# A change to a kernel

A Trainium2 kernel in raw Bass. Each change is traced through the code before it is run; then its result is given, and at the end why.

## The inputs

From the reference program:

~~~python
D_MODEL = 1024
BATCH = 1
SEQ = 2048
DEPTH = 1
DEC_BATCH = 8
DEC_SEQ = 8
PAST_LEN = 16384
PAGE_SIZE = 128
N_META = 16
HEAD_DIM = 64
ATT_HEADS = D_MODEL // HEAD_DIM
KV_HEADS = ATT_HEADS // 4
GQA_GROUP = ATT_HEADS // KV_HEADS
ATT_WIDTH = ATT_HEADS * HEAD_DIM
KV_WIDTH = KV_HEADS * HEAD_DIM
WINDOW = 128
ATT_SCALE = HEAD_DIM ** -0.5
ML_HEADS = 4
ML_WIDTH = D_MODEL
ML_DHEAD = ML_WIDTH // ML_HEADS
CHUNK = 128
ROPE_THETA = 10000.0
RMS_EPS = 1e-6
IN_WIDTHS = (ATT_WIDTH, KV_WIDTH, KV_WIDTH, ATT_WIDTH, ML_WIDTH, ML_WIDTH, ML_WIDTH, ML_WIDTH, ML_WIDTH, ML_HEADS, ML_HEADS, D_MODEL, D_MODEL)
N_IN = sum(IN_WIDTHS)
F_GATE_OFF = sum(IN_WIDTHS[:10])
kernel_name = "hybrid_swa_sink_mlstm_gated_merge_step"
_drawn_inputs = setup_inputs
def setup_inputs(seed: int = 0) -> dict:
    key = jax.random.key(seed)
    ks = jax.random.split(key, 20)
    f32 = jnp.float32
    x_prompt = jax.random.normal(ks[0], (BATCH, SEQ, D_MODEL), f32)
    x_sample = jax.random.normal(ks[1], (DEC_BATCH, DEC_SEQ, D_MODEL), f32)
    cache_win_k = jax.random.normal(ks[2], (DEPTH, DEC_BATCH, WINDOW, KV_HEADS, HEAD_DIM), f32)
    cache_win_v = jax.random.normal(ks[3], (DEPTH, DEC_BATCH, WINDOW, KV_HEADS, HEAD_DIM), f32)
    cache_meta_k = jax.random.normal(ks[4], (DEPTH, DEC_BATCH, N_META, KV_HEADS, HEAD_DIM), f32)
    cache_meta_v = jax.random.normal(ks[5], (DEPTH, DEC_BATCH, N_META, KV_HEADS, HEAD_DIM), f32)
    state_C = 0.05 * jax.random.normal(ks[6], (DEPTH, DEC_BATCH, ML_HEADS, ML_DHEAD, ML_DHEAD), f32)
    state_n = 0.1 * jnp.abs(jax.random.normal(ks[7], (DEPTH, DEC_BATCH, ML_HEADS, ML_DHEAD), f32))
    state_m = jax.random.normal(ks[8], (DEPTH, DEC_BATCH, ML_HEADS), f32)
    meta_tokens = jax.random.normal(ks[9], (N_META, D_MODEL), f32)
    g_pre = 1.0 + 0.05 * jax.random.normal(ks[10], (DEPTH, D_MODEL), f32)
    w_in = jax.random.normal(ks[11], (DEPTH, D_MODEL, N_IN), f32) * (D_MODEL ** -0.5)
    b_in = 0.02 * jax.random.normal(ks[12], (DEPTH, N_IN), f32)
    b_in = b_in.at[:, F_GATE_OFF:F_GATE_OFF + ML_HEADS].add(jnp.linspace(3.0, 6.0, ML_HEADS, dtype=f32))
    sinks = 0.5 * jax.random.normal(ks[13], (DEPTH, ATT_HEADS), f32)
    w_pa = jax.random.normal(ks[14], (DEPTH, ATT_WIDTH, D_MODEL), f32) * (ATT_WIDTH ** -0.5)
    w_pb = jax.random.normal(ks[15], (DEPTH, ML_WIDTH, D_MODEL), f32) * (ML_WIDTH ** -0.5)
    w_out = jax.random.normal(ks[16], (DEPTH, D_MODEL, D_MODEL), f32) * (D_MODEL ** -0.5)
    g_post = 1.0 + 0.05 * jax.random.normal(ks[17], (DEPTH, D_MODEL), f32)
    return {"x_prompt": x_prompt, "x_sample": x_sample,
            "cache_win_k": cache_win_k, "cache_win_v": cache_win_v,
            "cache_meta_k": cache_meta_k, "cache_meta_v": cache_meta_v,
            "state_C": state_C, "state_n": state_n, "state_m": state_m,
            "meta_tokens": meta_tokens, "g_pre": g_pre, "w_in": w_in, "b_in": b_in, "sinks": sinks,
            "w_pa": w_pa, "w_pb": w_pb, "w_out": w_out, "g_post": g_post}
def setup_inputs(seed=0):
    import zlib
    import numpy as np
    out = dict(_drawn_inputs(seed))
    spreads = {}
    factors = {'sinks': 8.0}
    for name, (base, spread) in spreads.items():
        noise = np.random.default_rng([zlib.crc32(name.encode()), seed]).standard_normal(out[name].shape)
        drawn = base * np.exp(spread * noise) if base else spread * noise
        out[name] = __import__('jax').numpy.asarray(drawn.astype(out[name].dtype))
    for name, factor in factors.items():
        out[name] = (out[name] * factor).astype(out[name].dtype)
    return out
~~~

## The kernel

This version passes the check below. Parts that the changes do not touch are left out, as marked.

~~~python
from contextlib import ExitStack
import numpy as np
import concourse.bass as bass
from concourse import mybir
F32 = mybir.dt.float32
F32R = mybir.dt.float32r
ACT = mybir.ActivationFunctionType
ALU = mybir.AluOpType
AX_X = mybir.AxisListType.X
P = 128
D = 1024
KT = D // P
SEQ = 2048
NMETA = 16
NB = 8
DT = 8
# ... lines 17 to 20 left out
KVH = 4
GRP = HEADS // KVH
HD = 64
HALF = HD // 2
MROWS = P // GRP
MH = 4
MD = 256
JD = MD // P
NPT = SEQ // P
NT = NPT + 1
# ... lines 31 to 47 left out
QZ_DIAG = JD * NB * DT + 2 * DT
# ... lines 49 to 60 left out
    chunks, ml, at = [], [], []
# ... lines 62 to 108 left out
        own = S0 + DT * b[:, None]
# ... lines 110 to 114 left out
        for row in range(P):
# ... lines 116 to 134 left out
def split_lo(eng, k, c, col):
    eng.wait_ge(k.stage_landed[stage_slot(k, c)], k.landed[c])
    eng.wait_ge(k.w_hi_ready, c + 1)
    eng.tensor_tensor(k.w_lo[:, :, col:col + P], staged(k, c), k.w_hi[:, :, col:col + P].bitcast(F32),
                      ALU.subtract).then_inc(k.w_lo_ready, 1)
def act_split_chunk(nc, k, c):
    nc.scalar.wait_ge(k.stage_landed[stage_slot(k, c)], k.landed[c])
    split_hi(nc, k, c, k.chunks[c][2])
def dve_split_chunk(nc, k, c):
    split_lo(nc.vector, k, c, k.chunks[c][2])
def load_chunk(eng, k, c):
    m, col, _ = k.chunks[c]
    former = [f for f in range(c) if stage_slot(k, f) == stage_slot(k, c)]
    if former:
        eng.wait_ge(k.w_hi_ready, former[-1] + 1)
        eng.wait_ge(k.w_lo_ready, former[-1] + 1)
    slot = staged(k, c)
    done = k.stage_landed[stage_slot(k, c)]
    if m == "kv":
        for i, cc in enumerate((C_KA, C_VA)):
            src = k.w_in[:, cc + col * HD:cc + (col + 1) * HD].rearrange("(t p) n -> p t n", p=P)
            eng.dma_start(slot[:, :, i * HD:(i + 1) * HD], src).then_inc(done, 16)
    else:
        eng.dma_start(slot, k.w_in[:, col:col + P].rearrange("(t p) n -> p t n", p=P)).then_inc(done, 16)
# ... lines 159 to 174 left out
def is_first(x, bound):
    return isinstance(x, int) and x < bound
# ... lines 177 to 184 left out
    src = k.h_t[tile] if isinstance(tile, int) else k.h_t[bass.ds(tile, 1)].rearrange("a p j n -> (a p) j n")
# ... lines 186 to 198 left out
def project(nc, out, hi, lo, k, col, n, between=None):
    for j in range(KT):
        if between is not None:
            between(j)
        nc.tensor.matmul(out, hi[:, j], k.w_hi[:, j, col:col + n], start=(j == 0), stop=False)
        nc.tensor.matmul(out, hi[:, j], k.w_lo[:, j, col:col + n], start=False, stop=False)
        last = nc.tensor.matmul(out, lo[:, j], k.w_hi[:, j, col:col + n], start=False, stop=(j == KT - 1))
    return last
def mlstm(nc, k):
    A, B, C = 0, 2 * MD, 4 * MD
    BASE = KVH * NT
    with ExitStack() as ctx:
        def sb(name, shape, dt=F32):
            return ctx.enter_context(nc.sbuf_tensor(name, shape, dt))
        def pb(name):
            return ctx.enter_context(nc.psum_tensor(name, [P, 512], F32))
        def sem(name):
            return k.sem(name)
# ... lines 217 to 223 left out
        to = sb("ml_to", [P, MD])
# ... lines 225 to 239 left out
        kwz = sb("ml_kwz", [P, NB, MD])
# ... lines 241 to 249 stand in the diff
        qat_ready, wlog_ready, wexp_ready = sem("qat_ready"), sem("wlog_ready"), sem("wexp_ready")
# ... lines 251 to 262 left out
        const_in, early_in = [sem("const_in0"), sem("const_in1")], sem("early_in")
# ... lines 264 to 284 left out
        def split_plan(h, t, part):
# ... lines 286 to 288 left out
            chunks = 10 if h + 1 < MH else 0
            return [((proj_a, proj_b, proj_c)[c // 4], NT * (h + 1), k.ML[h] + 10 + c)
                    for c in plan.get((t, part), ()) if c < chunks]
        def load_bias(eng, h):
            for i, c in enumerate((C_QM, C_KM, C_VM, C_OM, C_ZM)):
                eng.dma_start(bias[:, h % 2, i * MD:(i + 1) * MD],
                              k.b_in[0:1, c + h * MD:c + (h + 1) * MD].to_broadcast([P, MD])).then_inc(bias_in[h % 2], 16)
# ... lines 296 to 302 stand in the diff
                sp.dma_start(rows[:, n], k.rows_t[n:n + 1].to_broadcast([P, 2, P])).then_inc(rows_in[n], 16)
            def load_rows(n, u):
                sp.wait_ge(wlog_ready, n - 1)
                src = k.rows_t[n:n + 1] if isinstance(n, int) else k.rows_t[bass.ds(n, 1)]
                sp.dma_start(rows[:, u], src.to_broadcast([P, 2, P])).then_inc(rows_in[u], 16)
            def load_prep(unit):
                s, kt = unit // KH, unit % KH
                for half in range(2):
                    src = k.weights[s][half * LW + kt * P:half * LW + (kt + 1) * P]
# ... lines 312 to 399 left out
            sp.dma_start(y_dram(MH - 1, NPT), yt[:, last_n % 2]).then_inc(y_out[last_n % 2], 16)
# ... lines 401 to 404 left out
            sp.wait_ge(early_in, 32 * N_EARLY)
            sp.wait_ge(k.h_lo_ready, BASE + MH * NT + 1)
# ... lines 407 to 414 stand in the diff
                    act.wait_ge(s_done, n)
                    act.wait_ge(qat_ready, n)
                nc.scalar.activation(qkt[:, :, :], p_t[:, :].rearrange("p (j c) -> p j c", c=P),
# ... lines 418 to 495 left out
# ... lines 496 to 503 stand in the diff
                if not is_first(n, 1):
                    dve.wait_ge(qk_tr, n)
                    dve.wait_ge(kw_ready, n)
                V.tensor_tensor(qk[:, :], p_a[:, :], bias[:, h % 2, A:B], ALU.add).then_inc(qk_ready, 1)
            def evict_b(h, n, u):
                dve.wait_ge(proj_b, n + 1)
# ... lines 510 to 617 left out
        def _(pe):
# ... lines 619 to 631 left out
            def block_a(h, n, u, new, between=None):
                proj_ab(h, n, u, p_a, A, 2 * MD, proj_a, qk_ready, 4 if new else None, between)
            def block_b(h, n, u, new, between=None):
                proj_ab(h, n, u, p_b, B, 2 * MD, proj_b, vo_ready, 8 if new else None, between)
            def block_c(h, n, u, new, between=None):
                proj_ab(h, n, u, p_c, C, MD, proj_c, z_ready, 10 if new else None, between)
            def y_transposed(n):
                pe.wait_ge(y_ready, n + 1)
                pe.wait_ge(z_ready, n + 2)
# ... lines 641 to 648 stand in the diff
                last = isinstance(t, int) and t == NPT
                more = not (last and h == MH - 1)
# ... lines 651 to 667 left out
                if not is_first(n, 1):
                    pe.wait_ge(wqk_ready, n)
# ... lines 670 to 675 stand in the diff
                    if not is_first(n, 1):
# ... lines 677 to 695 left out
            def sample_rows(h, n, i):
# ... lines 697 to 704 left out
                for j in range(JD):
# ... lines 706 to 711 stand in the diff
# ... lines 712 to 745 left out
def attention(nc, k):
# ... lines 747 to 749 left out
    with ExitStack() as ctx:
        def sb(name, shape, dt=F32):
            return ctx.enter_context(nc.sbuf_tensor("at_" + name, shape, dt))
        def pb(name):
            return ctx.enter_context(nc.psum_tensor("at_bank_" + name, [P, 512], F32))
        def sem(name):
            return k.sem("at_" + name)
# ... lines 757 to 768 left out
        sink4 = sb("sink4", [GRP, KVH])
        sink = sb("sink", [P, HEADS])
        nsink = sb("nsink", [P, HEADS])
        sinks_s = sb("sinks_s", [P, 2, KVH])
        kwin = sb("kwin", [P, NB, KVH * HD])
        vwin = sb("vwin", [P, NB, KVH * HD])
# ... lines 775 to 791 left out
        headrow = sm[0:GRP, 0, 0:P]
# ... lines 793 to 799 left out
        pt = sb("pt", [P, GRP, 2 * P])
# ... lines 801 to 820 left out
        ig, fg = S["gates"][:, 0:MH, :], S["gates"][:, MH:2 * MH, :]
        lf, bt, gmax, m0, lastv, rows = S["lf"], S["bt"], S["gmax"], S["m0"], S["lastv"], S["rows"]
        L_B, L_G, L_BM, L_GM, L_B15, L_G15, L_M0 = 0, 64, 128, 132, 136, 140, 144
        p_a, p_b, p_t = pb("pa"), pb("pb"), pb("pt")
        p_s, p_p, p_o = [pb("ps0"), pb("ps1")], [pb("pp0"), pb("pp1")], pb("po")
        META = 3 * P
        c_in, cache_in = sem("c_in"), sem("cache_in")
        proj_a, proj_b = sem("proj_a"), sem("proj_b")
        qkv_ready, z_ready, rab_ready, rot_ready, bias_in = (sem("qkv_ready"), sem("z_ready"), sem("rab_ready"),
# ... lines 830 to 833 left out
        den_step, p_tr, pt_ready, o_done = sem("den_step"), sem("p_tr"), sem("pt_ready"), sem("o_done")
# ... lines 835 to 837 left out
        omask_ready, kvo_ready, setup = sem("omask_ready"), sem("kvo_ready"), sem("setup")
        smp_pe, smp_dve, smp_act = sem("smp_pe"), sem("smp_dve"), sem("smp_act")
        waited = sem("waited")
        sink_done, sink_ready, rep_done, vm_ready, smm_ready = (sem("sink_done"), sem("sink_ready"), sem("rep_done"),
                                                                sem("vm_ready"), sem("smm_ready"))
# ... lines 843 to 846 left out
        tr_lo, tr_hi, h_lo, h_hi = sem("tr_lo"), sem("tr_hi"), sem("h_lo"), sem("h_hi")
# ... lines 848 to 851 left out
        last_m = KVH * NT - 1
# ... lines 853 to 855 left out
        def h_free(eng, r):
            if r >= 2:
                eng.wait_ge(k.h_lo_ready, r - 1)
                eng.wait_ge(h_out[r % 2], 16 * (r // 2))
# ... lines 860 to 870 stand in the diff
            return (u + a) % 2
        @block.sync
        def _(sp):
            def load_bias(a):
                for c, width, at in ((C_QA, W, QC), (C_KA, HD, KC), (C_VA, HD, VC), (C_ZA, W, ZC)):
                    src = k.b_in[0:1, c + a * width:c + (a + 1) * width]
                    sp.dma_start(bias[:, a % 2, at:at + width], src.to_broadcast([P, width])).then_inc(bias_in, 16)
# ... lines 878 to 886 left out
            def store_h(r):
                sp.wait_ge(h_lo, r + 1)
                sp.wait_ge(h_hi, r + 1)
                sp.dma_start(k.h_t[r], k.h_raw[:, r % 2]).then_inc(h_out[r % 2], 16)
# ... lines 891 to 898 left out
            sp.dma_start(rcos[:, :, :], k.c_rcos).then_inc(c_in, 16)
            sp.dma_start(rsin[:, :, :], k.c_rsin).then_inc(c_in, 16)
            sp.dma_start(sink[:, :], k.sinks.to_broadcast([P, HEADS])).then_inc(c_in, 16)
            sp.dma_start(sink4[:, :], k.sinks.rearrange("o (a g) -> (o g) a", g=GRP),
                         allow_slow_non_contiguous=True).then_inc(c_in, 16)
            sp.dma_start(headrow, k.c_headrow).then_inc(c_in, 16)
# ... lines 905 to 912 stand in the diff
            sp.dma_start(perm[:, :, :, :], k.c_perm).then_inc(cache_in, 16)
            def y_dram(a, t):
# ... lines 915 to 922 stand in the diff
# ... lines 923 to 927 left out
                if t == 0 and a + 1 < KVH:
                    sp.wait_ge(z_ready, m + 1)
                    sp.wait_ge(qkv_ready, m + 1)
                    load_bias(a + 1)
                if t == 0:
                    for c in range(STG):
                        load_chunk(sp, k, k.AT[a] + 5 + c)
                if t == (14 if a == 0 else 3):
# ... lines 936 to 941 stand in the diff
# ... lines 942 to 970 left out
        def _(pool):
# ... lines 972 to 993 left out
            def slot(a, t, m, u, half):
# ... lines 995 to 1002 stand in the diff
                        pool.wait_ge(kv_out, 16 * (a * (2 * NB + 4) + (2 * NB + 2 if last else 0)))
                    pool.wait_ge(rot_ready, 2 * m + 2)
# ... lines 1005 to 1010 stand in the diff
        @block.scalar
        def _(act):
            def square(r):
                u = r % 2
                act.wait_ge(x_in[u], 16 * (r // 2 + 2 - u))
                if r >= 1:
                    act.wait_ge(sd_done, r)
                if r >= 2:
                    act.wait_ge(rs_done, r - 1)
                nc.scalar.activation(sq, x[u], ACT.Square, accum_out=ss[:, u:u + 1]).then_inc(sq_done, 1)
                act.wait_ge(sq_done, r + 1)
                nc.scalar.activation(sd[:, u:u + 1], ss[:, u:u + 1], ACT.Sqrt, bias=eps[:, 0:1],
                                     scale=1.0 / D).then_inc(sd_done, 1)
# ... lines 1024 to 1028 left out
            def split_made(r, projected):
# ... lines 1030 to 1033 left out
                nc.scalar.activation(k.h_hi[:, r % 2], k.h_raw[:, r % 2], ACT.Copy).then_inc(k.h_hi_ready, 1)
# ... lines 1035 to 1037 left out
            act.dma_start(S["bif"][:], k.b_in[0:1, C_IF:C_IF + 2 * MH].to_broadcast([P, 2 * MH])).then_inc(gate_in[1], 16)
# ... lines 1039 to 1055 stand in the diff
                tile0 = isinstance(t, int) and t == 0
                act.wait_ge(qk_tr, m + 1)
                if not is_first(m, 1):
# ... lines 1059 to 1071 left out
                if a == 0 and t + 3 < NT:
# ... lines 1073 to 1078 stand in the diff
                                         accum_out=rs[:, g:g + 1]).then_inc(exp_ready, 1)
# ... lines 1080 to 1089 left out
                for g in range(GRP):
                    act.wait_ge(p_tr, (GRP + 1) * m + g + 1)
                    if not is_first(m, 1):
                        act.wait_ge(o_done, m)
# ... lines 1094 to 1100 stand in the diff
            def act_split(c, a, t, m):
                if a == 0:
                    act.wait_ge(tr_hi, NT)
                    act.wait_ge(xn_done, NT)
# ... lines 1105 to 1112 stand in the diff
                    act.wait_ge(scan_dve, 1)
# ... lines 1114 to 1149 left out
        def _(dve):
# ... lines 1151 to 1157 left out
            def cos_sin(t, m):
                dve.wait_ge(qkv_ready, m + 1)
                if not is_first(m, 1):
                    dve.wait_ge(rot_ready, 2 * m)
                V.tensor_tensor(ra[:, :, :, :].rearrange("p a b c -> p (a b) c"),
                                qkv[:, 0:VC].rearrange("p (a c) -> p a c", c=HALF),
                                rcos[:, bass.ds(t, 1), :].to_broadcast([P, 2 * GRP + 2, HALF]), ALU.mult)
                V.tensor_tensor(rb[:, :, :, :].rearrange("p a b c -> p (a b) c"),
                                qkv[:, 0:VC].rearrange("p (a c) -> p a c", c=HALF),
                                rsin[:, bass.ds(t, 1), :].to_broadcast([P, 2 * GRP + 2, HALF]),
                                ALU.mult).then_inc(rab_ready, 1)
            def rotate(a, m, u):
                dve.wait_ge(rab_ready, m + 1)
                if not is_first(m, 1):
                    dve.wait_ge(qk_tr, m)
                kv_kept(a, m)
                n = GRP + 1
                V.tensor_tensor(qr[:, u, 0:n, 0, :], ra[:, :, 0, :], rb[:, :, 1, :], ALU.subtract)
                V.tensor_tensor(qr[:, u, 0:n, 1, :], ra[:, :, 1, :], rb[:, :, 0, :], ALU.add).then_inc(rot_ready, 1)
                V.tensor_tensor(qr[:, u, n, 0, :], ra[:, GRP, 0, :], rb[:, GRP, 1, :], ALU.subtract)
                V.tensor_tensor(qr[:, u, n, 1, :], ra[:, GRP, 1, :], rb[:, GRP, 0, :], ALU.add).then_inc(rot_ready, 1)
# ... lines 1179 to 1201 left out
            def evict_h(r):
                h_free(dve, r)
                dve.wait_ge(tr_hi, r + 1)
                V.tensor_copy(k.h_raw[:, r % 2, 4:8, :], h_bank(r, 1)[:, :].rearrange("p (a b) -> p a b", b=P)).then_inc(h_hi, 1)
# ... lines 1206 to 1234 stand in the diff
                more = not (last and a == KVH - 1)
# ... lines 1236 to 1414 left out
        def _(pe):
# ... lines 1416 to 1422 left out
            def block_b(a, m, u, new):
                if new:
                    pe.wait_ge(k.w_hi_ready, k.AT[a] + 4)
                    pe.wait_ge(k.w_lo_ready, k.AT[a] + 4)
                ready(a, m, u, z_ready)
                if m == 0:
                    pe.wait_ge(gate_lo, 1)
                w = W if a else W + GATES
                project(nc, p_b[:, 0:w], k.h_hi[:, u], k.h_lo[:, u], k, attn_base(a) + ZC, w).then_inc(proj_b, 1)
            def block_a(a, m, u, new):
                if new:
                    pe.wait_ge(k.w_hi_ready, k.AT[a] + 5)
                    pe.wait_ge(k.w_lo_ready, k.AT[a] + 5)
                ready(a, m, u, qkv_ready)
                project(nc, p_a[:, 0:ZC], k.h_hi[:, u], k.h_lo[:, u], k, attn_base(a), ZC).then_inc(proj_a, 1)
            def transposes_lo(r):
                pe.wait_ge(xn_done, r + 1)
                xr = xn[r % 2]
                for j in range(4):
# ... lines 1442 to 1448 stand in the diff
                q.then_inc(tr_hi, 1)
# ... lines 1450 to 1491 left out
                transposes_hi(r)
# ... lines 1493 to 1501 stand in the diff
                q.then_inc(y_tr, 1)
            def slot(a, t, m, u, half):
                tile0 = isinstance(t, int) and t == 0
                last = isinstance(t, int) and t == NPT
                more = not (last and a == KVH - 1)
                an = a + 1 if last else a
                pe.wait_ge(rot_ready, 2 * m + 2)
                if not is_first(m, 1):
                    pe.wait_ge(kt_ready, m)
                    pe.wait_ge(pt_ready, (GRP + 1) * m)
                    pe.wait_ge(smp_dve, DVE_N * (a if tile0 else a + 1))
                for j in range(2):
                    T.transpose(p_t[:, j * P:(j + 1) * P], qr[:, u, 2 * j:2 * j + 2].rearrange("p a b c -> p (a b c)"), k.ident[:, :])
# ... lines 1515 to 1520 stand in the diff
                        pe.wait_ge(yt_ready, m - 1)
                    block_b(an, m + 1, 1 - u, last)
# ... lines 1523 to 1533 left out
                if tile0:
                    sample_scores(a, m)
                    pe.wait_ge(v_ready, m + 1)
                    T.matmul(p_t[:, META:META + HD], meta_rep[:, :], vs[0:NMETA, key_slot(a, u), :],
                             start=True, stop=True).then_inc(rep_done, 1)
                else:
# ... lines 1540 to 1545 stand in the diff
# ... lines 1546 to 1630 left out
            def sample_order(a):
                pe.wait_ge(smp_dve, DVE_N * a + 14)
                for g in range(GRP):
                    for i in range(2):
                        own = slice(S0 + i * GRP * DT, S0 + (i + 1) * GRP * DT)
# ... lines 1636 to 1645 stand in the diff
N_PASS = 5
GA, PA, GB, PB, OUT = range(N_PASS)
N_ITEM = 1 + NPT // 2
# ... lines 1649 to 1653 left out
# ... lines 1654 to 1660 stand in the diff
SPLIT_BEFORE = (0, 3)
R11, R12, R21, R22 = range(4)
RAW_OF = {B11: R11, T1: R11, T2: R11, B21: R21, T3: R12, B22: R22, T4: R21}
# ... lines 1664 to 1674 left out
def is_single(g):
    return g % N_ITEM == N_PAIR_ITEMS
# ... lines 1677 to 1685 left out
def tile_rows(g):
    return (0,) if is_single(g) else (2 * (g % N_ITEM) + 1, 2 * (g % N_ITEM) + 2)
def row_order(g, row):
    return 2 * (g % N_ITEM) + row
def row_uses(passes, g, row):
    s, i = g // N_ITEM, g % N_ITEM
    return (N_ITEM - row) * passes.index(s) + i + 1
# ... lines 1693 to 1695 left out
    at, spare = [[0, 7, 8, 1, 2, 3, 4]], [5, 6]
    for s in range(1, N_PASS):
        old = at[-1]
        at.append([old[FORMER[b]] if b in FORMER else spare[(B11, T1).index(b)] for b in range(N_PAIR)])
        spare = [old[B11], old[B21]]
    return at
SLOT_AT = block_slots()
# ... lines 1703 to 1713 left out
    at = SLOT_AT[s][slot]
# ... lines 1715 to 1720 left out
    at = SLOT_AT[s][slot]
    src, rows = k.w_split[s, slot, :, part], slice(KH * part, KH * (part + 1))
# ... lines 1723 to 1730 left out
def tail(nc, k):
    with ExitStack() as ctx:
        def sb(name, shape, dt=F32):
            return ctx.enter_context(nc.sbuf_tensor("tl_" + name, shape, dt))
        def pb(name):
            return ctx.enter_context(nc.psum_tensor("tl_bank_" + name, [P, 512], F32))
        def sem(name):
            return k.sem("tl_" + name)
# ... lines 1739 to 1750 left out
        mt = bias[:, 0:D].rearrange("p (j n) -> p j n", n=P)
        gpost, junk = e[:, 2], e[:, 3]
        c_single = e[:, 2]
        bank_x, bank_y, bank_z = [pb("x0"), pb("x1")], [pb("y0"), pb("y1")], [pb("z0"), pb("z1")]
# ... lines 1755 to 1761 stand in the diff
        late_in = k.late_in
        c_out, single_out = [sem("c_out0"), sem("c_out1")], sem("single_out")
        e_in = [sem(f"e_in{i}") for i in range(4)]
        scaled = [sem("scaled0"), sem("scaled1")]
        tanh_ready = [sem("tanh0"), sem("tanh1")]
        merged = [sem("merged0"), sem("merged1")]
# ... lines 1768 to 1798 left out
        def wait_stored(eng, g, row):
            if is_single(g) and g // N_ITEM < PB:
                eng.wait_ge(single_out, 16 * (STORING.index(g // N_ITEM) + 1))
            else:
                eng.wait_ge(c_out[row], stores(g))
# ... lines 1804 to 1824 left out
        def _(sp):
# ... lines 1826 to 1831 left out
            def load_e(g, row):
# ... lines 1833 to 1837 left out
                if s == OUT:
                    if t == 0:
                        sp.dma_start(e[S0:P, 0], k.x_sample.rearrange("b t d -> (b t) d")).then_inc(e_in[0], 16)
                    else:
                        sp.dma_start(e[:, row], k.x_prompt[0, (t - 1) * P:t * P]).then_inc(e_in[row], 16)
# ... lines 1843 to 1854 stand in the diff
                    sp.wait_ge(tanh_ready[row], row_uses(GATING, g, row))
                    sp.dma_start((k.ga_t if s == GA else k.gb_t)[t], c_row(g, row)).then_inc(stored(g, row), 16)
                else:
                    sp.wait_ge(scaled[row], row_uses(SCALING, g, row))
                    if s == PA:
                        sp.dma_start(k.pa_t[t], c_row(g, row)).then_inc(stored(g, row), 16)
# ... lines 1861 to 1864 left out
            def begun(q):
                g = begins(q)
                return g if g is not None and 0 < g < G_ALL else None
# ... lines 1868 to 1874 left out
            for q in range(Q_ALL + 8):
# ... lines 1876 to 1893 left out
                if g is not None and (g // N_ITEM in (PA, PB) and g % N_ITEM or g == N_ITEM * OUT):
                    load_e(g, 0)
# ... lines 1896 to 1904 stand in the diff
                g = begun(q - 2)
                if g is not None and not is_single(g) and (g // N_ITEM in (PA, PB) or g == N_ITEM * OUT):
                    load_e(g, 1)
# ... lines 1908 to 1916 stand in the diff
                g = ended(q - 5, 1)
                if g is not None and g // N_ITEM == OUT:
# ... lines 1919 to 1928 left out
        def _(pool):
            G = nc.gpsimd
            def make_sums(g, which):
# ... lines 1932 to 1951 left out
                else:
                    if pair_before:
                        pool.wait_ge(a_lo, split_count(before + P7 + 1))
                    G.tensor_tensor(sums[:, 2], raw_block(g, 0, 0), raw_block(g, 1, 0),
                                    ALU.subtract).then_inc(sums_ready, 1)
                    pool.wait_ge(sums_ready, n + 2)
                    if pair_before:
# ... lines 1959 to 1964 stand in the diff
                s = g // N_ITEM
                if s == PB:
# ... lines 1967 to 1972 stand in the diff
# ... lines 1973 to 1981 left out
            for g in range(G_ALL + 1):
# ... lines 1983 to 1989 left out
                if g == G_ALL:
# ... lines 1991 to 1996 stand in the diff
# ... lines 1997 to 2236 left out
        def _(pe):
# ... lines 2238 to 2248 left out
            def product(q):
# ... lines 2250 to 2283 left out
                for t in range(KH):
                    hi, lo = a_part(q, 0)[:, t, :], a_part(q, 1)[:, t, :]
                    T.matmul(bank_of(bank, at), hi, w_row(at, 0, t), start=fresh and t == 0, stop=False,
                             skip_group_check=True)
                    T.matmul(bank_of(bank, at), hi, w_row(at, 1, t), start=False, stop=False, skip_group_check=True)
                    last = T.matmul(bank_of(bank, at), lo, w_row(at, 0, t), start=False, stop=t == KH - 1,
# ... lines 2290 to 2296 stand in the diff
                        transposes(g - 1, row)
def hybrid_layer(nc, k):
    with ExitStack() as ctx:
        def sb(name, shape, dt=F32):
            return ctx.enter_context(nc.sbuf_tensor(name, shape, dt))
        def sem(name):
            return ctx.enter_context(nc.semaphore(name))
        k.sem = sem
        k.chunks, k.ML, k.AT = all_chunks()
# ... lines 2306 to 2309 left out
        k.h_t = nc.dram_tensor("h_t", [NT, P, KT, P], F32).ap()
        k.y_t = nc.dram_tensor("y_t", [NT, P, 2 * KT, P], F32).ap()
        k.rows_t = nc.dram_tensor("rows_t", [MH * NT, 2, P], F32).ap()
        k.ga_t = nc.dram_tensor("ga_t", [NT, P, D], F32).ap()
        k.gb_t = nc.dram_tensor("gb_t", [NT, P, D], F32).ap()
        k.pa_t = nc.dram_tensor("pa_t", [NT, P, D], F32).ap()
# ... lines 2316 to 2321 stand in the diff
        k.ident = sb("ident", [P, P])
        with ExitStack() as under:
            def below(name, shape):
                return under.enter_context(nc.sbuf_tensor(name, shape, F32))
# ... lines 2326 to 2330 left out
        k.w_early = sb("w_early", [P, 2, 2, KH, LW], F32R)
        with nc.sbuf_tensor("w_plain", [P, 2, KT, W_COLS], F32) as k.w_plain:
# ... lines 2333 to 2337 left out
        k.a_all = sb("a_all", [P, 2, NA, KH, P], F32R)
        k.h_hi = k.a_all[:, 0].rearrange("p (u i) j n -> p u (i j) n", u=2)
        k.h_lo = k.a_all[:, 1].rearrange("p (u i) j n -> p u (i j) n", u=2)
        k.stage_landed = [sem(f"stage_landed{i}") for i in range(2 * STG)]
        k.w_hi_ready = sem("w_hi_ready")
        k.w_lo_ready = sem("w_lo_ready")
        k.h_in = [sem("h_in0"), sem("h_in1")]
        k.h_hi_ready = sem("h_hi_ready")
        k.h_lo_ready = sem("h_lo_ready")
# ... lines 2347 to 2364 left out
def mixers(nc, k, ctx):
    k.mixer_sems = []
    stage_sem = k.sem
    def mixer_sem(name):
# ... lines 2369 to 2374 stand in the diff
        k.stage_more = under.enter_context(nc.sbuf_tensor("stage_more", [P, STG, KT, P], F32))
        k.cs = under.enter_context(nc.sbuf_tensor("ml_cs", [P, NB, JD, MD + 1], F32))
    k.w_rest = ctx.enter_context(nc.sbuf_tensor("w_rest", [P, 2, 2, KH, LW], F32R))
    with nc.sbuf_tensor("cs_end", [P, 2 * NB], F32):
        mlstm(nc, k)
    k.sem = stage_sem
# ... lines 2381 to 2388 left out
        self.x_prompt, self.x_sample, self.cache_win_k, self.cache_win_v = (
            ins["x_prompt"], ins["x_sample"], ins["cache_win_k"], ins["cache_win_v"])
# ... lines 2391 to 2426 left out
~~~

## The check

Each version is built for the chip and then run in the instruction-level simulator with its race detector on. The run must end, and the outputs must be finite and agree with the reference within bounds. A version can fail by a data race, a semaphore race, a deadlock, NaN or inf, wrong values, a read of memory that it has not written, or a refusal by the build. The simulator fills memory that was never written with NaN and refuses most reads of bytes that still belong to an earlier tile.

## Change 1, to the kernel above

~~~diff
--- before.py
+++ after.py
@@ -241,9 +241,9 @@
         cs = k.cs
         nout = sb("ml_nout", [P, JD, NB * MH + MH])
         nrow = sb("ml_nrow", [NB * MH + MH, MD])
-        p_a, p_b, p_c, p_t = pb("ml_pa"), pb("ml_pb"), pb("ml_pc"), pb("ml_pt")
+        p_a, p_c, p_t, p_b = pb("ml_pa"), pb("ml_pc"), pb("ml_pt"), pb("ml_pb")
         p_s, p_n, p_u = pb("ml_ps"), pb("ml_pn"), [pb("ml_pu0"), pb("ml_pu1")]
-        proj_a, proj_b, proj_c = sem("proj_a"), sem("proj_b"), sem("proj_c")
+        proj_a, proj_b, proj_c = k.ml_proj_a, k.ml_proj_b, sem("proj_c")
         qk_ready, vo_ready, z_ready = sem("qk_ready"), sem("vo_ready"), sem("z_ready")
         qk_tr, qkt_ready = sem("qk_tr"), sem("qkt_ready")
         rows_in = [sem("rows_in0"), sem("rows_in1")]
@@ -296,7 +296,6 @@
         @block.sync
         def _(sp):
             load_bias(sp, 0)
-            load_chunk(sp, k, k.ML[0] + 9)
             sp.dma_start(lmask[:, :, :], k.c_lmask).then_inc(const_in[0], 16)
             sp.dma_start(seqcol[:, :, :], k.c_seqcol).then_inc(const_in[1], 16)
             for n in range(2):
@@ -407,8 +406,6 @@
             sp.wait_ge(k.h_in[1], h_landed(BASE + MH * NT + 1))
         @block.scalar
         def _(act):
-            for c in (7, 8, 9):
-                act_split_chunk(nc, k, k.ML[0] + c)
             def slot(h, t, n, u, half):
                 act.wait_ge(qk_tr, n + 1)
                 if not is_first(n, 1):
@@ -496,8 +493,6 @@
         def _(dve):
             V = nc.vector
             V.memset(vaug[:, :, MD:MD + 1], 1.0)
-            for c in (7, 8, 9):
-                dve_split_chunk(nc, k, k.ML[0] + c)
             def evict_a(h, n):
                 dve.wait_ge(bias_in[h % 2], 80 * (h // 2 + 1))
                 dve.wait_ge(proj_a, n + 1)
@@ -641,8 +636,6 @@
                 for j in range(JD):
                     q = T.transpose(p_c[:, MD + j * P:MD + (j + 1) * P], y[:, j * P:(j + 1) * P], k.ident[:, :])
                 q.then_inc(y_tr, 1)
-            block_a(0, 0, 0, True)
-            block_b(0, 0, 0, True)
             block_c(0, 0, 0, True)
             def slot(h, t, n, u, half):
                 tile0 = isinstance(t, int) and t == 0
@@ -670,6 +663,8 @@
                 for j in range(JD):
                     q = T.matmul(p_s[:, 2 * P:3 * P], qkt[:, JD + j, :], qkt[:, j, :], start=(j == 0), stop=(j == JD - 1))
                 q.then_inc(s_done, 1)
+                if not more:
+                    merge_product()
                 if tile0:
                     meta_state(h, n, u)
                 if more:
@@ -706,6 +701,18 @@
                     for b in (i, i + NB // 2):
                         T.matmul(p_n[sample_rows_of(b), 0:MD + 1] if b or j else p_n[:, 0:MD + 1], qz_rows(b, j), cs[:, b, j, :],
                                  start=(b == 0 and j == 0), stop=False, skip_group_check=True)
+            def merge_product():
+                pe.wait_ge(early_in, 32 * N_EARLY)
+                pe.wait_ge(k.h_hi_ready, BASE + MH * NT + 1)
+                pe.wait_ge(k.h_lo_ready, BASE + MH * NT + 1)
+                pe.wait_ge(qk_ready, MH * NT)
+                at, ring = SLOT_AT[0][B11], RING[0]
+                for i in range(KH):
+                    hi, lo = k.a_all[:, 0, ring, i], k.a_all[:, 1, ring, i]
+                    T.matmul(p_a[:, :], hi, k.w_early[:, at, 0, i], start=(i == 0), stop=False)
+                    T.matmul(p_a[:, :], hi, k.w_early[:, at, 1, i], start=False, stop=False)
+                    q = T.matmul(p_a[:, :], lo, k.w_early[:, at, 0, i], start=False, stop=(i == KH - 1))
+                q.then_inc(k.prod, 1)
             def meta_state(h, n, u):
                 pe.wait_ge(vo_ready, n + 1)
                 pe.wait_ge(kw_ready, n + 1)
@@ -860,11 +867,13 @@
         def chunk_splits(a, t):
             if a == 0:
                 own = {13: (0, 1), 14: (2, 3), 15: (4,)}.get(t, ())
-            elif a + 1 == KVH and t == NPT:
-                own = (5, 6)
+            elif a + 1 == KVH and t >= NPT - 1:
+                own = (5, 6) if t < NPT else (7, 8, 9)
             else:
                 own = (t - 2,) if 2 <= t < 7 else ()
             return [k.AT[a] + 5 + i for i in own]
+        def last_tile(a, t):
+            return a + 1 == KVH and t == NPT
         def pbank(g):
             return (p_s + p_p)[g]
         def key_slot(a, u):
@@ -905,8 +914,11 @@
             sp.dma_start(amask[:, :, :], k.c_amask).then_inc(c_in, 16)
             sp.dma_start(meta_rep[:, :], k.c_meta_rep).then_inc(c_in, 16)
             sp.dma_start(meta_own[:, :], k.c_meta_own).then_inc(c_in, 16)
-            for dst, src in ((kwin, k.cache_win_k), (vwin, k.cache_win_v)):
+            store_h(0)
+            for i, (dst, src) in enumerate(((kwin, k.cache_win_k), (vwin, k.cache_win_v))):
                 sp.dma_start(dst[:, :, :], src[0].rearrange("b w h d -> w b (h d)")).then_inc(cache_in, 16)
+                if i == 0:
+                    store_h(1)
             for dst, src in ((kmeta, k.cache_meta_k), (vmeta, k.cache_meta_v)):
                 sp.dma_start(dst[:, :], src[0].rearrange("b w h d -> (b w) (h d)")).then_inc(cache_in, 16)
             sp.dma_start(smask[:, :, :], k.c_smask).then_inc(cache_in, 16)
@@ -915,8 +927,6 @@
                 if isinstance(t, int):
                     return k.y_t[t, :, JD * a:JD * (a + 1), :]
                 return k.y_t[bass.ds(t, 1), :, JD * a:JD * (a + 1), :].rearrange("o p j n -> (o p) j n")
-            store_h(0)
-            store_h(1)
             load_x(4)
             store_h(2)
             def slot(a, t, m, u, half):
@@ -936,6 +946,8 @@
                     load_chunk(sp, k, k.AT[a] + 5 + STG)
                 if a + 1 == KVH and 4 <= t < 8:
                     load_chunk(sp, k, k.ML[0] + 1 + t)
+                if last_tile(a, t):
+                    load_chunk(sp, k, k.ML[0] + 9)
                 if not is_first(m, 1):
                     prev = (a - 1, NPT) if isinstance(t, int) and t == 0 else (a, t - 1)
                     sp.wait_ge(yt_ready, m)
@@ -995,8 +1007,6 @@
                 last = isinstance(t, int) and t == NPT
                 tile0 = isinstance(t, int) and t == 0
                 pool_split_h(nc, k, m + 2, u, (proj_a, m + 1))
-                for c in chunk_splits(a, t):
-                    split_lo(pool, k, c, k.chunks[c][2])
                 if tile0 or last:
                     first = 4 * a + (2 if last else 0)
                     if first:
@@ -1005,6 +1015,8 @@
                     nc.gpsimd.tensor_copy(kvo[:, 0, :], qr[:, u, GRP].rearrange("p a b -> p (a b)")).then_inc(kvo_ready, 1)
                     pool.wait_ge(v_ready, m + 1)
                     nc.gpsimd.tensor_copy(kvo[:, 1, :], vs[:, key_slot(a, u), :]).then_inc(kvo_ready, 1)
+                for c in chunk_splits(a, t):
+                    split_lo(pool, k, c, k.chunks[c][2])
                 if not (last and a == KVH - 1):
                     keep_v(a + 1 if last else a, t, m + 1, 1 - u)
             all_steps(KVH, slot)
@@ -1039,17 +1051,18 @@
             act.wait_ge(eps_set, 1)
             square(0)
             square(1)
-            for c in range(3):
-                act_split_chunk(nc, k, c)
+            act_split_chunk(nc, k, 0)
             evict_h(0)
+            act_split_chunk(nc, k, 1)
             split_made(0, None)
-            for c in range(3, 5):
+            for c in range(2, 4):
                 act_split_chunk(nc, k, c)
             act.wait_ge(gate_in[0], 16)
             nc.scalar.activation(k.w_hi[:, :, gate_cols], S["wif"][:], ACT.Copy).then_inc(gate_hi, 1)
             evict_h(1)
+            act_split_chunk(nc, k, 4)
+            square(2)
             split_made(1, None)
-            square(2)
             evict_h(2)
             square(3)
             def slot(a, t, m, u, half):
@@ -1073,6 +1086,10 @@
                     evict_h(t + 3)
                 if tile0:
                     sample_softmax(a)
+                own = chunk_splits(a, t)
+                if last_tile(a, t):
+                    act_split(own[0], a, t, m)
+                    own = own[1:]
                 act.wait_ge(nmx_ready, m + 1)
                 for g in range(GRP):
                     nc.scalar.activation(sm[:, g, :], sm[:, g, :], ACT.Exp, bias=nmx[:, g:g + 1], scale=HD ** -0.5,
@@ -1094,7 +1111,7 @@
                     nc.scalar.activation(pt[:, g, :], pbank(g)[:, 0:2 * P], ACT.Copy).then_inc(pt_ready, 1)
                 act.wait_ge(p_tr, (GRP + 1) * (m + 1))
                 nc.scalar.activation(ptm[:, :], p_t[:, META:META + P], ACT.Copy).then_inc(pt_ready, 1)
-                for c in chunk_splits(a, t):
+                for c in own:
                     act_split(c, a, t, m)
                 if a == 0 and t + 4 < NT:
                     square(t + 4)
@@ -1105,8 +1122,8 @@
                     if t == NPT - 1:
                         act.wait_ge(proj_b, NT)
                 else:
-                    act.wait_ge(proj_a, NT * a + 1 if t < NPT else NT * KVH)
-                    act.wait_ge(proj_b, NT * a + 1 if t < NPT else NT * KVH)
+                    act.wait_ge(proj_a, NT * a + 1 if t < NPT - 1 else NT * KVH)
+                    act.wait_ge(proj_b, NT * a + 1 if t < NPT - 1 else NT * KVH)
                 act_split_chunk(nc, k, c)
             def scan_step(t):
                 if t == 2:
@@ -1206,29 +1223,29 @@
             dve.wait_ge(first_in, 32)
             scale(0)
             scale(1)
-            for c in range(2):
-                dve_split_chunk(nc, k, c)
+            dve_split_chunk(nc, k, 0)
             evict_h(0)
-            for c in range(2, 5):
+            for c in range(1, 4):
                 dve_split_chunk(nc, k, c)
             dve.wait_ge(gate_hi, 1)
             V.tensor_tensor(k.w_lo[:, :, gate_cols], S["wif"][:], k.w_hi[:, :, gate_cols].bitcast(F32),
                             ALU.subtract).then_inc(gate_lo, 1)
             evict_h(1)
+            dve_split_chunk(nc, k, 4)
             scale(2)
             evict_z(0, 0, 0)
             evict_a(0, 0)
+            dve.wait_ge(c_in, 16 * 8)
+            dve.wait_ge(setup, 3)
+            cos_sin(0, 0)
+            rotate(0, 0, 0)
             evict_h(2)
-            dve.wait_ge(c_in, 16 * 8)
             V.tensor_scalar(nsink[:, :], sink[:, :], -1.0, None, ALU.mult).then_inc(sink_ready, 1)
             dve.wait_ge(sink_done, 1)
-            V.tensor_copy(sinks_s[:, 0, :], p_t[:, 0:KVH]).then_inc(sink_ready, 1)
+            V.tensor_copy(sinks_s[:, 0, :], p_s[1][:, 0:KVH]).then_inc(sink_ready, 1)
             dve.wait_ge(sink_ready, 2)
             V.tensor_scalar(sinks_s[:, 1, :], sinks_s[:, 0, :], -1.0, None, ALU.mult).then_inc(sink_ready, 1)
             dve.wait_ge(sink_ready, 3)
-            dve.wait_ge(setup, 3)
-            cos_sin(0, 0)
-            rotate(0, 0, 0)
             def slot(a, t, m, u, half):
                 tile0 = isinstance(t, int) and t == 0
                 last = isinstance(t, int) and t == NPT
@@ -1442,7 +1459,8 @@
                     q = T.transpose(h_bank(r, 0)[:, j * P:(j + 1) * P], xr[:, 0, j * P:(j + 1) * P], k.ident[:, :])
                 q.then_inc(tr_lo, 1)
             def transposes_hi(r):
-                pe.wait_ge(h_lo, r + 1)
+                if r >= 2:
+                    pe.wait_ge(h_lo, r + 1)
                 xr = xn[r % 2]
                 for j in range(4):
                     q = T.transpose(h_bank(r, 1)[:, j * P:(j + 1) * P], xr[:, 1, j * P:(j + 1) * P], k.ident[:, :])
@@ -1493,9 +1511,10 @@
             block_b(0, 0, 0, True)
             block_a(0, 0, 0, True)
             transposes_lo(2)
+            pe.wait_ge(c_in, 16 * 8)
+            pe.wait_ge(h_hi, 1)
+            T.matmul(p_s[1][:, 0:KVH], headrow, sink4[:, :], start=True, stop=True).then_inc(sink_done, 1)
             transposes_hi(2)
-            pe.wait_ge(c_in, 16 * 8)
-            T.matmul(p_t[:, 0:KVH], headrow, sink4[:, :], start=True, stop=True).then_inc(sink_done, 1)
             def y_transposed(m):
                 for j in range(JD):
                     q = T.transpose(p_b[:, W + j * P:W + (j + 1) * P], y[:, j * P:(j + 1) * P], k.ident[:, :])
@@ -1515,6 +1534,8 @@
                 T.transpose(p_t[:, 2 * P:3 * P], qr[:, u, GRP:GRP + 2].rearrange("p a b c -> p (a b c)"),
                             k.ident[:, :]).then_inc(qk_tr, 1)
                 if tile0:
+                    if is_first(m, 1):
+                        pe.wait_ge(sink_ready, 2)
                     sample_keys(a, u)
                 if more:
                     if not is_first(m, 1):
@@ -1540,6 +1561,9 @@
                     scores(m, range(GRP))
                 if more:
                     block_a(an, m + 1, 1 - u, last)
+                else:
+                    pe.wait_ge(qkv_ready, m + 1)
+                    mlstm_block(p_a, 0, 4, k.ml_proj_a)
                 if a == 0 and t + 3 < NT:
                     transposes_hi(t + 3)
                 if tile0:
@@ -1636,10 +1660,18 @@
                         q = T.matmul(p_t[own, P + g * HD:P + (g + 1) * HD], perm[:, i, g, own], os[:, i, :], start=True,
                                      stop=True, skip_group_check=True)
                 q.then_inc(smp_pe, 1)
+            def mlstm_block(bank, col, chunks, done):
+                pe.wait_ge(k.w_hi_ready, k.ML[0] + chunks)
+                pe.wait_ge(k.w_lo_ready, k.ML[0] + chunks)
+                pe.wait_ge(k.h_hi_ready, KVH * NT + 1)
+                pe.wait_ge(k.h_lo_ready, KVH * NT + 1)
+                project(nc, bank[:, :], k.h_hi[:, 0], k.h_lo[:, 0], k, col, 2 * MD).then_inc(done, 1)
             all_steps(KVH, slot)
             pe.wait_ge(y_ready, last_m + 1)
             pe.wait_ge(yt_ready, last_m)
             y_transposed(last_m)
+            pe.wait_ge(pt_ready, (GRP + 1) * (last_m + 1))
+            mlstm_block(p_s[0], 2 * MD, 8, k.ml_proj_b)
 LW = 512
 KH = KT // 2
 NA = 4
@@ -1654,7 +1686,7 @@
 B11, T1, T2, B21, T3, B22, T4 = range(7)
 PREP = (B11, T1, B21, T3, B22, T2, T4)
 FORMER = {T2: T1, B21: T2, T3: T4, B22: T3, T4: B22}
-LOAD_AT = {T2: (-9, -8), B21: (-6, -4), T3: (-3, -2), B22: (-1, 0), T4: (2, 3)}
+LOAD_AT = {T2: (-9, -8), B21: (-7, -6), T3: (-4, -3), B22: (-2, -1), T4: (0, 1)}
 N_SLOT = 9
 N_EARLY = 4
 RING = (0, 2, 3, 1)
@@ -1755,7 +1787,7 @@
         bank_t = [pb("t0"), pb("t1")]
         w_in = [sem(f"w_in{i}") for i in range(N_SLOT)]
         raw_in = [sem("raw_in0"), sem("raw_in1")]
-        sums_ready, a_hi, a_lo, prod = sem("sums_ready"), sem("a_hi"), sem("a_lo"), sem("prod")
+        sums_ready, a_hi, a_lo, prod = sem("sums_ready"), sem("a_hi"), sem("a_lo"), k.prod
         t1_ready, u2_ready, u2b_ready = sem("t1_ready"), sem("u2_ready"), sem("u2b_ready")
         p5_ready, p7_ready, s5_ready = sem("p5_ready"), sem("p7_ready"), sem("s5_ready")
         c11_ready, c12_ready, c21_ready, c22_ready = sem("c11"), sem("c12"), sem("c21"), sem("c22")
@@ -1843,12 +1875,6 @@
                 else:
                     wait_stored(sp, g - N_ITEM, row)
                     sp.dma_start(e[:, row], (k.ga_t if s == PA else k.gb_t)[t]).then_inc(e_in[row], 16)
-            def load_pa(g, row):
-                if row_uses((PB,), g, row) > 1:
-                    sp.wait_ge(merged[row], row_uses((PB,), g, row) - 1)
-                elif row == 0:
-                    wait_stored(sp, N_ITEM * PB - 1, 0)
-                sp.dma_start(e[:, 2 + row], k.pa_t[tile_rows(g)[row]]).then_inc(e_in[2 + row], 16)
             def store(g, row):
                 s, t = g // N_ITEM, tile_rows(g)[row]
                 if s in GATING:
@@ -1896,9 +1922,6 @@
                 g = ended(q - 1, 0)
                 if g is not None and g // N_ITEM in (GA, PA, GB):
                     store(g, 0)
-                g = begun(q - 2)
-                if g is not None and g // N_ITEM == PB:
-                    load_pa(g, 0)
                 g = ended(q - 2, 1)
                 if g is not None and g // N_ITEM in (GA, PA, GB):
                     store(g, 1)
@@ -1908,9 +1931,6 @@
                 g = ended(q - 3, 0)
                 if g is not None and g // N_ITEM == OUT:
                     store(g, 0)
-                g = begun(q - 4)
-                if g is not None and g // N_ITEM == PB and not is_single(g):
-                    load_pa(g, 1)
                 g = begun(q - 5)
                 if g is not None and g > N_ITEM * OUT:
                     load_e(g, 0)
@@ -1959,6 +1979,14 @@
                         pool.wait_ge(a_lo, split_count(before + P3 + 1))
                     G.tensor_tensor(sums[:, 3], raw_block(g, 0, 1), sums[:, 1],
                                     ALU.subtract).then_inc(sums_ready, 1)
+            def load_pa(g, row):
+                if row >= len(tile_rows(g)):
+                    return
+                if row_uses((PB,), g, row) > 1:
+                    pool.wait_ge(merged[row], row_uses((PB,), g, row) - 1)
+                elif row == 0:
+                    wait_stored(pool, N_ITEM * PB - 1, 0)
+                pool.dma_start(e[:, 2 + row], k.pa_t[tile_rows(g)[row]]).then_inc(e_in[2 + row], 16)
             def finish(g, row):
                 if g < 0 or row >= len(tile_rows(g)):
                     return
@@ -1967,6 +1995,8 @@
                     pool.wait_ge(scaled[row], row_uses(SCALING, g, row))
                     pool.wait_ge(e_in[2 + row], 16 * row_uses((PB,), g, row))
                     G.tensor_tensor(c[:, row], c[:, row], e[:, 2 + row], ALU.add).then_inc(merged[row], 1)
+                    if (g + 1) // N_ITEM == PB:
+                        load_pa(g + 1, row)
                 elif s == OUT:
                     pool.wait_ge(normed, row_order(g, row) + 1)
                     pool.wait_ge(e_in[row], 16 * row_uses(SCALING, g, row))
@@ -1991,6 +2021,9 @@
                     break
                 if (s, i) == (PA, 3):
                     make_db(2)
+                if (s, i) == (PB, 0):
+                    load_pa(g, 1)
+                    load_pa(g, 0)
                 m = pairs_before(g)
                 if not is_single(g):
                     pool.wait_ge(u2_ready, m + 1)
@@ -2290,7 +2323,8 @@
                                     skip_group_check=True)
                 last.then_inc(prod, 1)
             for q in range(Q_ALL):
-                product(q)
+                if q:
+                    product(q)
                 for row in range(2):
                     g = begins(q - 1 - 2 * row)
                     if g and row < len(tile_rows(g - 1)) and (g - 1) // N_ITEM == PB:
@@ -2316,6 +2350,7 @@
         k.m_t = nc.dram_tensor("m_t", [NT, P, KT, P], F32).ap()
         k.at_y_out, k.at_kv_out = [sem("at_y_out0"), sem("at_y_out1")], sem("at_kv_out")
         k.ml_y_out, k.ml_c_out = [sem("ml_y_out0"), sem("ml_y_out1")], sem("ml_c_out")
+        k.prod = sem("tl_prod")
         k.late_in = {slot: sem(f"late_in{slot}") for slot in (T3, B22, T4)}
         k.w_split = nc.dram_tensor("w_split", [N_PASS, N_PAIR, P, 2, KH, LW], F32).ap()
         k.weights = (k.w_in[:, C_GA:C_GA + D], k.w_pa, k.w_in[:, C_GB:C_GB + D], k.w_pb, k.w_out)
@@ -2369,6 +2404,7 @@
         k.mixer_sems.append(nc.alloc_semaphore(name=name))
         return k.mixer_sems[-1]
     k.sem = mixer_sem
+    k.ml_proj_a, k.ml_proj_b = k.sem("ml_proj_a"), k.sem("ml_proj_b")
     gate_results(k)
     attention(nc, k)
     with ExitStack() as under:
~~~

### Trace

1. The hunks in order, without judgement:
 - The `ml_*` PSUM tensors are reordered, and `proj_a`/`proj_b` alias `k.ml_proj_a`/`k.ml_proj_b`.
 - mlstm loses its load of chunk ML[0]+9, the ACT and DVE splits of 7, 8, 9, and the first `block_a` and `block_b`.
 - `merge_product` is new, on `p_a` with `k.prod`.
 - `chunk_splits` puts 5, 6 at t=15 and 7, 8, 9 at t=16. `last_tile` is new.
 - SP: `store_h(0)` and `store_h(1)` come earlier, and chunk 9 is loaded in the last tile.
 - Pool: the splits follow the kvo copies.
 - The ACT and DVE start-up is reordered. The sink matmul moves from `p_t` to `p_s[1]`. `transposes_hi` drops its `h_lo` wait for r<2.
 - PE: two `mlstm_block` calls.
 - Tail: `LOAD_AT` is earlier, `load_pa` moves from SP to Pool, and `product(0)` is skipped.
 - New semaphore objects are allocated earlier.

2. Banks. Attention allocates pa=0, pb=1, pt=2, ps0=3, ps1=4, pp0=5, pp1=6, po=7 if allocation is in order. mlstm now gives ml_pa=0, ml_pc=1, ml_pt=2, ml_pb=3, ps=4, pn=5, pu=6,7. The early blocks write attention's `p_a` (0) and `p_s[0]` (3), which are exactly ml_pa and ml_pb. Under the old order ml_pb would have been bank 1, so the reorder is what makes the handover consistent.

3. Is bank 0 free for the early block a? In the slot with m=67, `pe.wait_ge(qkv_ready, m + 1)` needs 68, so DVE has evicted tile 67 from `p_a`. Bank 3 waits `pt_ready >= 5*68`, so ACT has read all p banks of the last tile. The score readers come before those exponentials. Both are covered.

4. Operands of the early blocks. Block a uses columns 0..511, chunks 0..3, and waits ML[0]+4. Block b uses 512..1023, chunks 4..7, and waits ML[0]+8. `h_hi_ready >= 69` means index 68, and 68%2=0 matches `k.h_hi[:, 0]`. ACT produces it at m=66, after `proj_a >= 67`, and Pool the matching `k.h_lo[:, 0]` through `pool_split_h(m + 2)`. Each block increments once, and `evict_a` with n=0 waits 1. The next `block_a` adds the second. The counts hold.

5. Are attention's w columns overwritten too early by chunks 5, 6 at t=15? `act_split` now waits `proj_a` and `proj_b` at NT*KVH=68 for t>=15. PE issues projection 68 in slot m=66, the same slot, without needing these chunks. ACT therefore waits on something that arrives. Pool's `split_lo` waits `w_hi_ready`, which follows ACT. There is no cycle and no early write.

6. Chunk 9. The load schedule (STG at t=0, then one each at t=3..7) fits four slots: chunk 9's former is 5. SP at t=16 waits both ready counts of ML[0]+6, met by slot t=15. ACT splits 7 first, then 8 and 9 at the end, so `w_hi_ready` stays in chunk order; 5 and 6 came a slot earlier. Pool follows 7, 8, 9 in order. Whether `stage_slot` gives chunk 9 a slot that exists inside attention stands in left-out lines. `block_c(0,0,0,True)` needs ML[0]+10, now produced in attention.

7. Pool's move of the splits behind kvo: the waits added in front are `kv_out`, `rot_ready` and `v_ready`, none of which depends on chunks 7..9. In attention, PE's block b alone needs one of them, chunk 7, after `all_steps`. This closes.

8. Start-up. SP has issued eight `c_in` transfers (rcos, rsin, sink, sink4, headrow, amask, meta_rep, meta_own) before `store_h(0)`, so `c_in >= 128` is reachable. `store_h(0)` needs both evictions of h(0): ACT does one after chunk 0, DVE after its split of chunk 0. `store_h(1)` needs chunks 1..3 and `gate_in[0]`. Chunk 4 had to be loaded before the old `store_h`, as `evict_h(1)` then followed its split. Nothing moved behind `store_h(1)` except the vwin and later cache loads, which no printed early step awaits.

9. DVE's split of chunk 1 waits `w_hi_ready >= 2`. ACT reaches it after `evict_h(0)`, which needs only PE's `tr_lo`. PE `block_b` waits four chunks and `gate_lo`; `block_a` waits five, and chunk 4 is split after `evict_h(1)`, which depends on neither block. No ring.

10. The sink in `p_s[1]`: the matmul waits `h_hi >= 1`, the eviction of h(0)'s upper half, which fits h_bank(0,1) being that bank. The body of `h_bank` is not printed. DVE copies the sink after `evict_h(2)`, which needs `transposes_hi(2)`, and PE issues that right after the sink. Before reuse, PE takes `pe.wait_ge(sink_ready, 2)` at m=0 ahead of `sample_keys` and the scores. DVE's rotate before the sink copy needs only its own `qkv_ready` and `rab_ready`, and `c_in` and `setup`. The queue transposes into `p_t` no longer meet the sink.

11. Dropping the `h_lo` wait for r=0,1: the Trainium skill's PSUM page says any two engines on one bank and quadrant collide, so ACT's read of h_bank(r,0) must be in another bank than PE's write of h_bank(r,1). Each half takes 4*128 fp32 = a full 2 KiB, so two halves can share only by reuse. The kept wait at r>=2 suggests reuse there only. It remains unseen.

12. `merge_product` is called at n=67. `qk_ready >= 68` frees bank 0. `h_*_ready >= 137` is index 136, half 0, and Pool's split for it belongs to n=66. Ring 0 is the first four K tiles of half 0. SLOT_AT[0][B11]=0, and `k.w_early[:, 0, part, i]` fits [P,2,2,KH,LW]. `early_in` at 32*N_EARLY was already SP's own closing wait. Its 12 matmuls end with one `k.prod` increment, replacing `product(0)`. `k.prod` is made before `k.sem = mixer_sem`, so it is outside the mixer list. Tail x0 is bank 0 in order; `bank_of` is unseen.

13. `load_pa` on Pool. PB item 0 row 1 has use 1 and takes no wait. Does anything order pa_t's store before it? On SP the older `load_e` wait on `c_out` did so. The c row is reused in GB, and its writer must await the PA store; Pool then waits later GB results such as `u2_ready`. That chain plausibly carries it, though the c writer's wait is unprinted. Row 0 waits `single_out` for GB, which frees `c_single`=e[:,2]. Item i+1 waits `merged[row]` at i+1, signalled just before by Pool itself. The PB single at row 0 waits 8; row 1 returns. Then (g+1)//N_ITEM is OUT and no load follows. Counts of `e_in[2+row]` match 16*(i+1) for item i.

14. Could Pool's `single_out` wait stall SP? GB's single is stored at `ended(q - 1, 0)`. Whether SP awaits sums of PB's first item before that is in left-out lines. The `LOAD_AT` shift only makes SP wait for computed former uses one or two products sooner; the slots' guards are left out as well.

15. Weighing. No printed line yields a fault. The riskiest new accesses are Pool's unguarded first row 1 read of pa_t and PE's early write of `p_s[0]`; the latter closes with `pe.wait_ge(pt_ready, (GRP + 1) * (last_m + 1))`. The former rests on a transitive order. The forecast is a pass, with a data race as the main remaining risk.

Verdict before the run: it passes the check (chance of passing: 73 in 100).

### Result

The version read memory that it had not written, or went out of bounds.

~~~text
RuntimeError: Attempt to read data for psum tensor ml_pa (id: 9) accessed memory that's potentially conflicting with
  - at_bank_pa (line 761, 
~~~

## Trying a fix

The message, cut after "line 761,", refuses a read of `ml_pa` because its bytes still belong to `at_bank_pa`. Attention calls `mlstm_block(p_a, 0, 4, k.ml_proj_a)`, so PE writes the first product through attention's tensor. mlstm then allocates `pb("ml_pa")` over the same bank, and `evict_a` reads it with no write through that name. Removing `block_a(0, 0, 0, True)` set it off: sharing a bank is not sharing a tensor. The same slip stands in `mlstm_block(p_s[0], ...)` against `ml_pb`, and in `merge_product`, which writes `ml_pa` while the tail likely reads `x0`. This repair gives each handover one tensor that outlives the phases. `hybrid_layer` allocates it beside `k.prod`; naming it only in mlstm would come after attention's write.

~~~diff
--- before.py
+++ after.py
@@ -242,5 +242,5 @@
         nout = sb("ml_nout", [P, JD, NB * MH + MH])
         nrow = sb("ml_nrow", [NB * MH + MH, MD])
-        p_a, p_c, p_t, p_b = pb("ml_pa"), pb("ml_pc"), pb("ml_pt"), pb("ml_pb")
+        p_a, p_c, p_t, p_b = k.bank_a, pb("ml_pc"), pb("ml_pt"), k.bank_b
         p_s, p_n, p_u = pb("ml_ps"), pb("ml_pn"), [pb("ml_pu0"), pb("ml_pu1")]
         proj_a, proj_b, proj_c = k.ml_proj_a, k.ml_proj_b, sem("proj_c")
@@ -829,6 +829,6 @@
         lf, bt, gmax, m0, lastv, rows = S["lf"], S["bt"], S["gmax"], S["m0"], S["lastv"], S["rows"]
         L_B, L_G, L_BM, L_GM, L_B15, L_G15, L_M0 = 0, 64, 128, 132, 136, 140, 144
-        p_a, p_b, p_t = pb("pa"), pb("pb"), pb("pt")
-        p_s, p_p, p_o = [pb("ps0"), pb("ps1")], [pb("pp0"), pb("pp1")], pb("po")
+        p_a, p_b, p_t = k.bank_a, pb("pb"), pb("pt")
+        p_s, p_p, p_o = [k.bank_b, pb("ps1")], [pb("pp0"), pb("pp1")], pb("po")
         META = 3 * P
         c_in, cache_in = sem("c_in"), sem("cache_in")
@@ -1784,5 +1784,5 @@
         gpost, junk = e[:, 2], e[:, 3]
         c_single = e[:, 2]
-        bank_x, bank_y, bank_z = [pb("x0"), pb("x1")], [pb("y0"), pb("y1")], [pb("z0"), pb("z1")]
+        bank_x, bank_y, bank_z = [k.bank_a, pb("x1")], [pb("y0"), k.bank_b], [pb("z0"), pb("z1")]
         bank_t = [pb("t0"), pb("t1")]
         w_in = [sem(f"w_in{i}") for i in range(N_SLOT)]
@@ -2352,4 +2352,6 @@
         k.ml_y_out, k.ml_c_out = [sem("ml_y_out0"), sem("ml_y_out1")], sem("ml_c_out")
         k.prod = sem("tl_prod")
+        k.bank_a = ctx.enter_context(nc.psum_tensor("bank_a", [P, 512], F32))
+        k.bank_b = ctx.enter_context(nc.psum_tensor("bank_b", [P, 512], F32))
         k.late_in = {slot: sem(f"late_in{slot}") for slot in (T3, B22, T4)}
         k.w_split = nc.dram_tensor("w_split", [N_PASS, N_PAIR, P, 2, KH, LW], F32).ap()
~~~

Writer and reader now name one tensor at all three handovers. Each phase holds two shared banks and six of its own, eight in all. With in-order allocation, the banks correspond between phases as in the failing version; `y1` takes `k.bank_b` for that reason. The remaining risks are that product 0 belongs in a bank other than `x0`, which is decided in left-out lines, and a race or wait fault in the rest of the change that this refusal hid. Chance of passing: 77 in 100.

The patched version passed the check.

The run confirms that one shared tensor at each handover satisfies the check, though the patched version was not run on a chip. The products, the waits and, with in-order allocation, the way the banks correspond between phases stay as they were, though some bank numbers shift, so the patch quiets an ownership check. It also frees the handovers from relying on allocation order, and gives up nothing of the change. That the tail reads product 0 from `x0` rested on left-out lines, and no run tested the `k.bank_b` or tail hunks alone.

## Why change 1 failed

The deciding rule comes from the check's text: most reads of bytes that still belong to an earlier tile are refused, and here that held even at the same address and with semaphore order. Before the change, mlstm's own `block_a` and `block_b` wrote under the names that mlstm reads.

For the reported pair likely only the checker objects: the two tensors overlap, the Trainium skill's PSUM page says that tensors aliasing a bank share its physical written-bits, and `proj_a` orders the read. Exact base addresses are not printed.

The trace in hindsight. Step 2 found the handover, "exactly ml_pa and ml_pb", and closed it with "the reorder is what makes the handover consistent". It assumed that equal addresses suffice for a reader under another name. Both `pb` helpers make new tensors with `nc.psum_tensor`. Asking who writes mlstm's `p_a` under its own name before `evict_a` with n=0 gives nobody.

Step 4 repeated the slip on the reader's side, where it checked only that `evict_a` waits 1. Step 12 repeated it for the tail: "Tail x0 is bank 0 in order" settles an address, not which tensor the reader names. Step 15 closed the early `p_s[0]` write with the `pt_ready` wait, which protects earlier readers and does nothing for the later read as `ml_pb`. Its sentence "No printed line yields a fault" was false.

Step 13's doubt over `load_pa` is not touched by the repair: the patched version keeps that code and passes.

To carry over. When a change moves a producer into an earlier phase that allocates its own tensors, in PSUM or SBUF, check that the later reader uses the same tensor object; for most reads, matching bank order and semaphores do not satisfy this simulator.
